# A change to a kernel

A Trainium2 kernel in Tile. Each change is traced through the code before it is run; then its result is given, and at the end why.

## The inputs

From the reference program:

~~~python
D_MODEL = 1024
BATCH = 1
SEQ = 1024
DEPTH = 1
DEC_BATCH = 1
DEC_SEQ = 64
PAST_LEN = 1024
CHUNK = 64
EPS = 1e-6
NEG_INF = -1e30
RET_HEADS = 4
RET_DK = 256
RET_DV = D_MODEL // RET_HEADS
ROPE_BASE = 10000.0
SWA_HEADS = 16
SWA_KV_HEADS = 2
SWA_GROUP = SWA_HEADS // SWA_KV_HEADS
SWA_HD = 64
WINDOW = 128
WIN_CHUNKS = WINDOW // CHUNK
REL_BUCKETS = 32
REL_MAX_DIST = 128
N_MEM = 256
MEM_HEADS = 4
MEM_HD = D_MODEL // MEM_HEADS
D_FF = -(-(8 * D_MODEL) // (3 * 256)) * 256
SPLIT_SIZES = (RET_HEADS * RET_DK, RET_HEADS * RET_DK, RET_HEADS * RET_DV, RET_HEADS * RET_DV,
               SWA_HEADS * SWA_HD, SWA_KV_HEADS * SWA_HD, SWA_KV_HEADS * SWA_HD, D_MODEL, D_MODEL)
SPLIT_OFFS = tuple(int(o) for o in np.cumsum(SPLIT_SIZES)[:-1])
D_IN = sum(SPLIT_SIZES)
kernel_name = 'hybrid_retention_swa_stream_step'
~~~

The reference program's inputs, by name, type and shape:

~~~text
x_prompt: float32 [1, 1024, 1024]
x_sample: float32 [1, 64, 1024]
cache_ret_state: float32 [1, 1, 4, 256, 256]
cache_swa_k: float32 [1, 1, 128, 2, 64]
cache_swa_v: float32 [1, 1, 128, 2, 64]
cache_mem_k: float32 [1, 1, 256, 4, 256]
cache_mem_v: float32 [1, 1, 256, 4, 256]
mem_prompt: float32 [1, 256, 1024]
rel_bias: float32 [32, 16]
g_attn: float32 [1, 1024]
w_in: float32 [1, 1024, 7424]
w_ret_out: float32 [1, 1024, 1024]
w_swa_out: float32 [1, 1024, 1024]
w_mix_out: float32 [1, 1024, 1024]
swa_sinks: float32 [1, 16]
g_cross: float32 [1, 1024]
g_mem: float32 [1, 1024]
w_cq: float32 [1, 1024, 1024]
w_mk: float32 [1, 1024, 1024]
w_mv: float32 [1, 1024, 1024]
w_co: float32 [1, 1024, 1024]
g_ffn: float32 [1, 1024]
w_gate: float32 [1, 1024, 2816]
w_up: float32 [1, 1024, 2816]
w_down: float32 [1, 2816, 1024]
g_final: float32 [1024]
~~~

## The kernel

This version passes the check below. Parts that the changes do not touch are left out, as marked.

~~~python
import math
from contextlib import ExitStack
import numpy as np
import concourse.bacc as bacc
import concourse.bass as bass
import concourse.tile as tile
from concourse import mybir
from concourse.bass_utils import run_bass_kernel_spmd
F32 = mybir.dt.float32
F32R = mybir.dt.float32r
AF = mybir.ActivationFunctionType
ALU = mybir.AluOpType
# ... lines 13 to 15 left out
P = 128
D = 1024
KT = D // P
SEQ = 1024
SMP = 64
T = SEQ + SMP
CH = ((0, 384), (384, 384), (768, 320))
CQ = ((0, 256), (256, 256), (512, 256), (768, 320))
BLK = 256
NBLK = SEQ // BLK
H = 4
# ... lines 27 to 33 stand in the diff
KC = SEQ + P + SMP
def shape_constants():
    f32 = np.float32
    half = 128
    inv = f32(10000.0) ** (-np.arange(half, dtype=f32) / f32(half))
    ang = np.arange(T, dtype=f32)[None, :] * inv[:, None]
    rope = np.stack([np.cos(ang), np.sin(ang)], axis=1).astype(f32)
    lg = np.log(1.0 - 2.0 ** (-5.0 - np.arange(H, dtype=np.float64)))
    j = np.arange(BLK)[:, None]
# ... lines 43 to 45 left out
    dmask = np.zeros((H, P, 2 * BLK + SMP), f32)
    gdec = np.zeros((H, P, BLK), f32)
    kdec = np.zeros((P, H, 3), f32)
    decay = np.zeros((H, 2), np.float64)
    for h in range(H):
# ... lines 51 to 64 left out
    onehot = np.zeros((32, 256), f32)
    onehot[bucket, np.arange(255)] = 1.0
    return {
        "c_rope": rope,
        "c_dmask": dmask,
        "c_gdec": gdec,
        "c_kdec": kdec,
        "c_onehot": onehot,
        "c_ident": np.eye(P, dtype=f32),
# ... lines 74 to 80 stand in the diff
        self.nc, self.tc, self.io, self.decay = nc, tc, io, decay
    def load(self, out, in_):
        self.nc.sync.dma_start(out, in_)
    def store(self, out, in_):
        self.nc.sync.dma_start(out, in_)
    def split(self, src, hi, lo):
        self.nc.scalar.copy(hi, src)
        self.nc.vector.tensor_tensor(out=lo, in0=src, in1=hi.bitcast(F32), op=ALU.subtract)
    def unit(self, src, shape):
        n = int(np.prod(shape))
        raw = self.wp.tile([P, 1024], F32, tag="wraw", bufs=2, name="wraw")
        self.load(raw[:, :n], src)
        hi = self.wp.tile([P, 1024], F32R, tag="whi", bufs=3, name="whi")
        lo = self.wp.tile([P, 1024], F32R, tag="wlo", bufs=3, name="wlo")
        self.split(raw[:, :n], hi[:, :n], lo[:, :n])
        r = lambda t: t[:, :n].rearrange("p (a b) -> p a b", a=shape[0])
        return r(hi), r(lo)
    def mm3(self, ps, wh, wl, xh, xl, start, stop):
        mm = self.nc.tensor.matmul
        mm(ps, wh, xh, start=start, stop=False)
        mm(ps, wh, xl, start=False, stop=False)
        mm(ps, wl, xh, start=False, stop=stop)
    def dense(self, unit, xs, c0, n, k0=0):
        ps = self.pd.tile([P, 512], F32, tag="d", name="pd")
        wh, wl = unit
        nk = len(xs)
        for k in range(nk):
            self.mm3(ps[:, :n], wh[:, k0 + k, :], wl[:, k0 + k, :],
                     xs[k][:, 0, c0:c0 + n], xs[k][:, 1, c0:c0 + n], k == 0, k == nk - 1)
        return ps[:, :n]
    def gained(self, dst, c0, n, src, g, k):
        nc = self.nc
        hi, lo = dst[:, 0, c0:c0 + n], dst[:, 1, c0:c0 + n]
        nc.scalar.mul(hi, src, g[:, k:k + 1])
        nc.vector.scalar_tensor_tensor(lo, src, g[:, k:k + 1], hi.bitcast(F32), ALU.mult, ALU.subtract)
    def add_square(self, acc, src, first, pool, n):
        nc = self.nc
        if first:
            nc.scalar.activation(acc, src, AF.Square)
        else:
# ... lines 121 to 138 stand in the diff
            cp = ctx.enter_context(tc.tile_pool(name="const", bufs=1))
            self.wp = ctx.enter_context(tc.tile_pool(name="weights", bufs=2))
            self.pd = ctx.enter_context(tc.tile_pool(name="pd", bufs=3, space=PSUM))
# ... lines 142 to 171 stand in the diff
    def start_phase(self):
        nc, tc, io = self.nc, self.tc, self.io
        with ExitStack() as ctx:
            sp = ctx.enter_context(tc.tile_pool(name="sp", bufs=2))
            s1 = ctx.enter_context(tc.tile_pool(name="s1", bufs=1))
            g_mem = self.gains[:, 4, :]
            mraw = s1.tile([P, KT, NMEM], F32, name="mraw")
# ... lines 179 to 200 stand in the diff
                    ps = self.pd.tile([P, 512], F32, tag="d", name="pmv")
                    for k in range(KT):
                        wh, wl = us[k // 4]
                        x = ms[:, k, :, t * P:(t + 1) * P]
                        self.mm3(ps[:, :256], x[:, 0], x[:, 1], wh[:, k % 4, :], wl[:, k % 4, :],
                                 k == 0, k == KT - 1)
                    o = sp.tile([P, 256], F32, tag="mo", name="mv_o")
# ... lines 208 to 225 stand in the diff
            self.ra = ctx.enter_context(tc.tile_pool(name="ra", bufs=1))
            self.pr = ctx.enter_context(tc.tile_pool(name="pr", bufs=1, space=PSUM))
            cs = self.ra.tile([P, 2, T], F32, name="cs")
            self.load(cs, io["c_rope"])
            for i in range(2):
                nc.vector.tensor_tensor(out=cs[:, i, :], in0=cs[:, i, :], in1=self.rstd, op=ALU.mult)
            kdec = self.ra.tile([P, H, 3], F32, name="kdec")
            self.load(kdec, io["c_kdec"])
            for h in range(H):
                v, vs = self.project_v(h)
                k = self.project_rope(io["w_k"], h, cs, "k")
                q = self.project_rope(io["w_q"], h, cs, "q")
                self.retention(h, q, k, v, vs, kdec)
            self.project_gate("w_rg", 0, self.ra)
    def project_v(self, h):
        nc, io = self.nc, self.io
# ... lines 242 to 260 stand in the diff
                else:
                    vs = self.ra.tile([P, 256], F32, tag="vs", bufs=2, name="vs")
                    nc.scalar.mul(vs[SMP:], ps[SMP:, :256], self.rtok[SMP:, t:t + 1])
            if b < NBLK:
                blocks.append(vb)
        return blocks, vs
    def project_rope(self, w, h, cs, tag):
        nc = self.nc
        us = [self.unit(w[2 * h + i], (KT, P)) for i in range(2)]
        out = []
        for c0, n in CQ:
            a = self.dense(us[0], self.xs, c0, n)
            b = self.dense(us[1], self.xs, c0, n)
            o = self.ra.tile([P, 2, 320], F32, tag=tag, bufs=5, name=tag)
            ta = self.ra.tile([P, 2, 320], F32, tag="ropea", bufs=1, name="ropea")
            tb = self.ra.tile([P, 2, 320], F32, tag="ropeb", bufs=1, name="ropeb")
            tab = cs[:, :, c0:c0 + n]
            bc = lambda x: x.unsqueeze(1).broadcast_to([P, 2, n])
            nc.vector.tensor_tensor(out=ta[:, :, :n], in0=bc(a), in1=tab, op=ALU.mult)
            nc.vector.tensor_tensor(out=tb[:, :, :n], in0=bc(b), in1=tab, op=ALU.mult)
            nc.vector.tensor_tensor(out=o[:, 0, :n], in0=ta[:, 0, :n], in1=tb[:, 1, :n], op=ALU.subtract)
            nc.vector.tensor_tensor(out=o[:, 1, :n], in0=ta[:, 1, :n], in1=tb[:, 0, :n], op=ALU.add)
            out.append(o)
        return out
    def retention(self, h, q, k, v, vs, kdec):
        nc, io = self.nc, self.io
        mm = nc.tensor.matmul
        ra, pr = self.ra, self.pr
        dm = ra.tile([P, 2 * BLK + SMP], F32, tag="dm", bufs=1, name="dm")
        self.load(dm, io["c_dmask"][h])
        gd = ra.tile([P, BLK], F32, tag="gd", bufs=1, name="gd")
        self.load(gd, io["c_gdec"][h])
        g256, g64 = float(self.decay[h][0]), float(self.decay[h][1])
        state = st = None
        for b in range(NBLK):
            qf, kf, vb = q[b][:, :, :BLK], k[b][:, :, :BLK], v[b]
            qs = ra.tile([P, 2, 2, BLK], F32R, tag="qs", bufs=1, name="qs")
            ks = ra.tile([P, 2, 2, BLK], F32R, tag="ks", bufs=1, name="ks")
# ... lines 299 to 342 left out
            if b < NBLK - 1:
                st = ra.tile([P, 2, 2, BLK], F32R, tag="st", bufs=1, name="st")
                self.split(state, st[:, 0], st[:, 1])
            self.ret_out(h, po, gd, b * BLK, BLK)
        self.store(io["o_rsp"][h].rearrange("(t p) e -> p t e", p=P), state)
        qf, kf = q[3][:, :, BLK:BLK + SMP], k[3][:, :, BLK - SMP:BLK + SMP]
        s0 = ra.tile([P, 2, BLK], F32, tag="state", bufs=2, name="s0")
        self.load(s0, io["cstate"][h].rearrange("(t p) e -> p t e", p=P))
        pk = pr.tile([P, 2, BLK], F32, tag="tr", bufs=2, name="pks")
        for dt in range(2):
            nc.tensor.transpose(pk[:, 0, dt * P:(dt + 1) * P], kf[:, dt, :], self.ident)
        kt = ra.tile([P, BLK], F32, tag="kts", bufs=1, name="kts")
        nc.vector.tensor_scalar(kt[SMP:], pk[SMP:, 0, :], kdec[SMP:, h, 2:3], None, ALU.mult)
        pss = pr.tile([P, 2, BLK], F32, tag="s", bufs=1, name="psss")
        for dt in range(2):
            mm(pss[:, 0, :SMP], kf[:, dt, :], qf[:, dt, :], start=dt == 0, stop=dt == 1)
        sf = ra.tile([P, SMP], F32, tag="sfs", bufs=1, name="sfs")
        nc.vector.tensor_tensor(out=sf[SMP:], in0=pss[SMP:, 0, :SMP], in1=dm[SMP:, 2 * BLK:], op=ALU.mult)
        po = pr.tile([P, 2, BLK], F32, tag="o", bufs=1, name="pos")
        for et in range(2):
            es = slice(et * P, (et + 1) * P)
            for dt in range(2):
                mm(po[:, et, :SMP], s0[:, dt, es], qf[:, dt, :], start=dt == 0, stop=False)
            mm(po[:, et, :SMP], vs[SMP:, es], sf[SMP:], start=False, stop=True)
        pkv = pr.tile([P, 2, BLK], F32, tag="kv", bufs=1, name="pkvs")
        for dt in range(2):
            mm(pkv[:, dt, :], kt[SMP:, dt * P:(dt + 1) * P], vs[SMP:], start=True, stop=True)
        new = ra.tile([P, 2, BLK], F32, tag="state", bufs=2, name="states")
        nc.vector.scalar_tensor_tensor(new, s0, g64, pkv, ALU.mult, ALU.add)
        self.store(io["o_rss"][h].rearrange("(t p) e -> p t e", p=P), new)
        self.ret_out(h, po, gd, SEQ, SMP)
    def ret_out(self, h, po, gd, c0, n):
        nc, ra = self.nc, self.ra
        o = ra.tile([P, 2, BLK], F32, tag="o", bufs=1, name="ret_o")
        sq = ra.tile([P, 2, BLK], F32, tag="osq", bufs=1, name="ret_sq")
        bc = lambda x: x.unsqueeze(1).broadcast_to([P, 2, n])
        nc.vector.tensor_tensor(out=o[:, :, :n], in0=po[:, :, :n], in1=bc(gd[:, :n]), op=ALU.mult)
        nc.scalar.activation(sq[:, :, :n], o[:, :, :n], AF.Square)
        pn = self.pr.tile([P, 2, BLK], F32, tag="tr", bufs=2, name="pn")
# ... lines 382 to 389 stand in the diff
        nc, io = self.nc, self.io
        for m in range(KT):
            u = self.unit(io[w][m], (KT, P))
            for c0, n in CH:
                ps = self.dense(u, self.xs, c0, n)
                o = pool.tile([P, 384], F32, tag="gout", bufs=2, name="gout")
                nc.vector.tensor_tensor(out=o[:, :n], in0=ps, in1=self.rstd[:, c0:c0 + n], op=ALU.mult)
                self.store(self.d_gate[idx][m, :, c0:c0 + n], o[:, :n])
    def swa_phase(self):
        nc, tc, io = self.nc, self.tc, self.io
        with ExitStack() as ctx:
            sc = ctx.enter_context(tc.tile_pool(name="sc", bufs=1))
# ... lines 402 to 416 stand in the diff
                for e in range(2):
                    head = 2 * pr + e
                    src = self.d_rb[head, 63:63 + 64 * 255].rearrange("(i c) -> i c", c=255)[:, :NKEY]
                    self.load(bias[e * 64:(e + 1) * 64, pr, :], src)
            for e in range(2):
                src = io["sinks"].rearrange("o (a b) -> o a b", b=2)[:, :, e].broadcast_to([64, NPAIR])
                self.load(sinks[e * 64:(e + 1) * 64, :], src)
            kT = sc.tile([P, KC], F32, name="kT")
            vT = sc.tile([P, KC], F32, name="vT")
            qT = sc.tile([P, 17, KT, 64], F32, name="qT")
            self.load(kT[:, SEQ:SEQ + P], io["ckT"])
            self.load(vT[:, SEQ:SEQ + P], io["cvT"])
            for w, dst in (("w_sk", kT), ("w_sv", vT)):
                u = self.unit(io[w], (KT, P))
                for c0, n in CH:
                    ps = self.dense(u, self.xs, c0, n)
                    m = min(n, SEQ - c0)
                    nc.vector.tensor_tensor(out=dst[:, c0:c0 + m], in0=ps[:, :m], in1=self.rstd[:, c0:c0 + m], op=ALU.mult)
                    if m < n:
                        nc.vector.tensor_tensor(out=dst[:, SEQ + P:KC], in0=ps[:, m:n], in1=self.rstd[:, SEQ:T], op=ALU.mult)
            for src, o in ((kT, "o_sk"), (vT, "o_sv")):
                self.store(io[o][0], src[:, SEQ - P:SEQ])
                self.store(io[o][1], src[:, SEQ + SMP:KC])
            vtok = []
            for off in (0, 64):
                tiles = []
                for t in range((KC - off + P - 1) // P):
# ... lines 444 to 446 left out
                    nc.tensor.transpose(pt[:n, :P], vT[:, lo:lo + n], self.ident)
                    vt = sc.tile([P, P], F32, name=f"vt{off}_{t}")
                    nc.scalar.copy(vt[:n, :], pt[:n, :P])
                    tiles.append(vt)
                vtok.append(tiles)
            for m in range(KT):
                u = self.unit(io["w_sq"][m], (KT, P))
# ... lines 454 to 459 left out
            for c in range(17):
# ... lines 461 to 465 left out
                for kv in range(2):
# ... lines 467 to 478 left out
                    nc.vector.tensor_scalar(nm, nm, -1.0, None, ALU.mult)
                    den = sw.tile([P, 4], F32, tag="den", name="den")
                    es = sw.tile([P, 4], F32, tag="es", name="es")
                    nc.vector.tensor_tensor(out=es, in0=sinks[:, pairs], in1=nm, op=ALU.add)
                    for i in range(4):
                        nc.scalar.activation(t[:, i, :nk], t[:, i, :nk], AF.Exp, bias=nm[:, i:i + 1],
                                             accum_out=den[:, i:i + 1])
                    nc.scalar.activation(es, es, AF.Exp)
                    nc.vector.tensor_tensor(out=den, in0=den, in1=es, op=ALU.add)
                    nc.vector.reciprocal(den, den)
                    for i in range(4):
                        nc.vector.tensor_scalar(t[:, i, :nk], t[:, i, :nk], den[:, i:i + 1], None, ALU.mult)
                    parts = []
                    for k0 in range(0, nk, P):
                        n = min(P, nk - k0)
                        pp = pw.tile([P, 512], F32, tag=f"pt{len(parts)}", name="pp")
                        for i in range(4):
                            nc.tensor.transpose(pp[:n, i * P:(i + 1) * P], t[:, i, k0:k0 + n], self.ident)
# ... lines 497 to 501 left out
                        off = ks + k0
                        parts.append((vtok[(off // 64) % 2][off // P], pT, n))
                    for i, (vt, pT, n) in enumerate(parts):
                        mm(po[rows, :], vt[:n, rows], pT[:n, :], start=i == 0, stop=i == len(parts) - 1)
                if c % 2 == 0:
                    osb = sw.tile([P, KT, 2, 64], F32, tag="osb", name="osb")
                nc.vector.tensor_copy(osb[:, :, c % 2, :], po.rearrange("p (m q) -> p m q", q=64))
                if c % 2 == 1 or c == 16:
                    n = 128 if c % 2 == 1 else 64
                    c0 = (c // 2) * P
                    self.store(self.d_swa[:, :, c0:c0 + n].rearrange("m p c -> p m c"),
                               osb.rearrange("p m a q -> p m (a q)")[:, :, :n])
            self.project_gate("w_ga", 1, sw)
# ... lines 515 to 525 stand in the diff
                    a, g = ld(), ld()
                    self.load(a[:, :n], self.d_ret[k, :, c0:c0 + n])
                    self.load(g[:, :n], self.d_gate[0][k, :, c0:c0 + n])
# ... lines 529 to 586 stand in the diff
        with ExitStack() as ctx:
            cp = ctx.enter_context(tc.tile_pool(name="cp", bufs=1))
            pc = ctx.enter_context(tc.tile_pool(name="pc", bufs=1, space=PSUM))
            t2 = lambda name: cp.tile([P, 2, 256], F32, tag="t2", bufs=4, name=name)
            outs = [None] * H
            def small_softmax(ps, rows, units, p):
                nm = cp.tile([P, 2], F32, tag="nm", bufs=2, name="cnm")
                den = cp.tile([P, 2], F32, tag="den", bufs=2, name="cden")
                nc.vector.tensor_reduce(nm[:rows, :units], ps[:rows, :units, :], AX.X, ALU.max)
                nc.vector.tensor_scalar(nm[:rows, :units], nm[:rows, :units], -1.0 / 16, None, ALU.mult)
                for i in range(units):
                    nc.scalar.activation(p[:rows, i, :], ps[:rows, i, :], AF.Exp, bias=nm[:rows, i:i + 1], scale=1.0 / 16,
                                         accum_out=den[:rows, i:i + 1])
                nc.vector.reciprocal(den[:rows, :units], den[:rows, :units])
                for i in range(units):
                    nc.vector.tensor_scalar(p[:rows, i, :], p[:rows, i, :], den[:rows, i:i + 1], None, ALU.mult)
            def attend(h):
                us = [self.unit(io["w_cq"][2 * h + i], (KT, P)) for i in range(2)]
                hl = []
                for src in (self.d_mk, self.d_mv):
                    raw = t2("mraw")
                    self.load(raw, src[h])
                    s = cp.tile([P, 2, 2, 256], F32R, tag=f"m{len(hl)}", bufs=1, name="mkv")
                    self.split(raw, s[:, 0], s[:, 1])
                    hl.append(s)
                mk, mv = hl
                outs[h] = self.ring_tiles(2, "co")
                for c0, n in CQ:
                    ps = [self.dense(us[i], self.xs, c0, n) for i in range(2)]
                    qf = t2("qf")
                    for i in range(2):
                        nc.vector.tensor_tensor(out=qf[:, i, :], in0=ps[i][:, :256], in1=self.rstd[:, c0:c0 + 256], op=ALU.mult)
                    qs = cp.tile([P, 2, 2, 256], F32R, tag="qs", bufs=2, name="cqs")
                    self.split(qf, qs[:, 0], qs[:, 1])
                    if n > 256:
                        qsm = cp.tile([P, 2, SMP], F32, tag="qsm", bufs=1, name="qsm")
# ... lines 623 to 625 left out
                    for t in range(2):
                        for dt in range(2):
                            q = qs[:, :, dt, t * P:(t + 1) * P]
                            self.mm3(pss[:, t, :], q[:, 0], q[:, 1], mk[:, 0, dt, :], mk[:, 1, dt, :], dt == 0, dt == 1)
                    p = t2("p")
                    small_softmax(pss, P, 2, p)
                    pt = pc.tile([P, 2, 256], F32, tag="t", bufs=1, name="cpt")
                    for kt in range(2):
                        for t in range(2):
                            nc.tensor.transpose(pt[:, kt, t * P:(t + 1) * P], p[:, t, kt * P:(kt + 1) * P], self.ident)
                    pT = cp.tile([P, 2, 2, 256], F32R, tag="pT", bufs=1, name="cpT")
                    self.split(pt, pT[:, 0], pT[:, 1])
                    po = pc.tile([P, 2, 256], F32, tag="o", bufs=2, name="cpo")
                    for dt in range(2):
                        dd = slice(dt * P, (dt + 1) * P)
                        for kt in range(2):
                            self.mm3(po[:, dt, :], mv[:, 0, kt, dd], mv[:, 1, kt, dd], pT[:, 0, kt, :], pT[:, 1, kt, :],
                                     kt == 0, kt == 1)
                    for dt in range(2):
                        o = outs[h][dt]
                        self.split(po[:, dt, :], o[:, 0, c0:c0 + 256], o[:, 1, c0:c0 + 256])
                ck, cv = t2("ck"), t2("cv")
                self.load(ck, io["cmkT"][h])
                self.load(cv, io["cmv"][h])
                pss = pc.tile([P, 2, 256], F32, tag="s", bufs=2, name="csss")
                for dt in range(2):
                    mm(pss[:SMP, 0, :], qsm[:, dt, :], ck[:, dt, :], start=dt == 0, stop=dt == 1)
                p = t2("ps")
                small_softmax(pss, SMP, 1, p)
                pt = pc.tile([P, 2, 256], F32, tag="t", bufs=1, name="cpts")
                for kt in range(2):
                    nc.tensor.transpose(pt[:, kt, :SMP], p[:SMP, 0, kt * P:(kt + 1) * P], self.ident[:SMP, :SMP])
                pT = cp.tile([P, 2, SMP], F32, tag="pTs", bufs=1, name="cpTs")
                nc.vector.tensor_copy(pT, pt[:, :, :SMP])
                po = pc.tile([P, 2, 256], F32, tag="o", bufs=2, name="cpos")
                for dt in range(2):
                    for kt in range(2):
                        mm(po[:, dt, :SMP], cv[:, kt, dt * P:(dt + 1) * P], pT[:, kt, :], start=kt == 0, stop=kt == 1)
# ... lines 664 to 692 stand in the diff
        with ExitStack() as ctx:
            fp = ctx.enter_context(tc.tile_pool(name="ff", bufs=2))
# ... lines 695 to 710 stand in the diff
                        pu = self.dense(uu, self.xs, c0, n)
                        a = fp.tile([P, 384], F32, tag="a", name="fa")[:, :n]
                        b = fp.tile([P, 384], F32, tag="b", name="fb")[:, :n]
                        nc.vector.tensor_tensor(out=a, in0=pg, in1=r, op=ALU.mult)
                        nc.scalar.activation(a, a, AF.Silu)
# ... lines 716 to 744 stand in the diff
    return np.ascontiguousarray(w.reshape(k // P, P, m // P, P).transpose(2, 1, 0, 3))
def halves(w):
    k, m = w.shape
    return np.ascontiguousarray(w.reshape(2, 4, P, m // 256, 256).transpose(3, 0, 2, 1, 4))
def kernel(**inputs):
    a = {k: np.asarray(v) for k, v in inputs.items()}
    consts, decay = shape_constants()
    arr = dict(consts)
    x = np.concatenate([a["x_prompt"][0], a["x_sample"][0]], axis=0)
    arr["xT"] = np.ascontiguousarray(x.T).reshape(KT, P, T)
    arr["memT"] = np.ascontiguousarray(a["mem_prompt"][0].T.reshape(KT, P, NMEM).transpose(1, 0, 2))
    gains = np.stack([a["g_attn"][0], a["g_cross"][0], a["g_ffn"][0], a["g_final"], a["g_mem"][0]])
    arr["g_all"] = np.ascontiguousarray(gains.reshape(5, KT, P).transpose(2, 0, 1))
# ... lines 758 to 764 left out
    arr["w_sq"] = tiles(part[4].reshape(D, 2, 8, 64).transpose(0, 2, 1, 3).reshape(D, D))
# ... lines 766 to 769 left out
    arr["w_ret_out"] = tiles(a["w_ret_out"][0])
    arr["w_swa_out"] = tiles(a["w_swa_out"][0].reshape(2, 8, 64, D).transpose(1, 0, 2, 3).reshape(D, D))
    for n in ("w_mix_out", "w_cq", "w_mk", "w_co", "w_gate", "w_up", "w_down"):
        arr[n] = tiles(a[n][0])
    arr["w_mv"] = halves(a["w_mv"][0])
    arr["rel_bias"] = a["rel_bias"]
    arr["sinks"] = a["swa_sinks"]
    arr["cstate"] = a["cache_ret_state"][0, 0]
    arr["ckT"] = a["cache_swa_k"][0, 0].reshape(P, P).T
    arr["cvT"] = a["cache_swa_v"][0, 0].reshape(P, P).T
    arr["cmkT"] = a["cache_mem_k"][0, 0].transpose(1, 2, 0).reshape(H, 2, P, NMEM).transpose(0, 2, 1, 3)
    arr["cmv"] = a["cache_mem_v"][0, 0].reshape(2, P, H, 256).transpose(2, 1, 0, 3)
    arr = {k: np.ascontiguousarray(v) for k, v in arr.items()}
    nc = bacc.Bacc("TRN2", target_bir_lowering=False, num_devices=1)
    io = {k: nc.dram_tensor(k, v.shape, mybir.dt.from_np(v.dtype), kind="ExternalInput").ap() for k, v in arr.items()}
    outs = {
# ... lines 786 to 788 left out
    for k, s in outs.items():
        io[k] = nc.dram_tensor(k, s, F32, kind="ExternalOutput").ap()
# ... lines 791 to 804 left out
~~~

## The check

Each version is built for the chip and then run in the instruction-level simulator with its race detector on. The run must end, and the outputs must be finite and agree with the reference within bounds. A version can fail by a data race, a semaphore race, a deadlock, NaN or inf, wrong values, a read of memory that it has not written, or a refusal by the build. The simulator fills memory that was never written with NaN and refuses most reads of bytes that still belong to an earlier tile. Tile gives a tile its slot at its first write; tiles of one tag take their slots in the order in which the code first writes them, while other ready work may be reordered; a deadlock over slots is found when the kernel is built.

## Change 1, to the kernel above

~~~diff
--- before.py
+++ after.py
@@ -27,7 +27,7 @@
 NMEM = 256
 DFF = 2816
 FT = DFF // P
-GROUPS = (7, 7, 6, 2)
+GROUPS = (8, 8, 6)
 EPS = 1e-6
 NPAIR = 8
 NKEY = 192
@@ -74,7 +74,7 @@
     }, decay
 def build(nc, io, decay):
     ctx = ExitStack()
-    with tile.TileContext(nc) as tc, ctx:
+    with tile.TileContext(nc, schedule_with_timeline_sim=True) as tc, ctx:
         Kernel(nc, tc, io, decay).run()
 class Kernel:
     def __init__(self, nc, tc, io, decay):
@@ -121,18 +121,28 @@
             sq = pool.tile([P, 384], F32, tag="sq", bufs=1, name="sq")
             nc.scalar.activation(sq[:, :n], src, AF.Square)
             nc.vector.tensor_tensor(out=acc, in0=acc, in1=sq[:, :n], op=ALU.add)
-    def to_rstd(self, acc, n, count):
+    def rsqrt(self, out, ps, count, pool, tag):
         nc = self.nc
+        shape = list(out.shape)
+        v = pool.tile(shape, F32, tag=tag + "v", bufs=1, name="rs_v")
+        t = pool.tile(shape, F32, tag=tag + "t", bufs=1, name="rs_t")
+        nc.vector.tensor_scalar(v, ps, 1.0 / count, EPS, ALU.mult, ALU.add)
+        nc.scalar.activation(out, v, AF.Sqrt)
+        nc.vector.reciprocal(out, out)
+        nc.vector.tensor_tensor(out=t, in0=out, in1=out, op=ALU.mult)
+        nc.vector.scalar_tensor_tensor(t, t, -0.5, v, ALU.mult, ALU.mult)
+        nc.vector.scalar_tensor_tensor(out, t, 1.5, out, ALU.add, ALU.mult)
+    def to_rstd(self, acc, n, count, pool):
         ps = self.pd.tile([P, 512], F32, tag="d", name="pn")
-        nc.tensor.matmul(ps[:, :n], self.ones, acc, start=True, stop=True)
-        nc.scalar.activation(acc, ps[:, :n], AF.Sqrt, bias=self.eps, scale=1.0 / count)
-        nc.vector.reciprocal(acc, acc)
-    def token_rstd(self, out, acc, n_tok, col):
-        nc = self.nc
+        self.nc.tensor.matmul(ps[:, :n], self.ones, acc, start=True, stop=True)
+        self.rsqrt(acc, ps[:, :n], count, pool, f"n{n}")
+    def token_rstd(self, out, acc, starts, pool):
+        nt = len(starts)
         ps = self.pd.tile([P, 512], F32, tag="d", name="pt")
-        nc.tensor.matmul(ps[:n_tok, :2], acc, self.ones[:, :2], start=True, stop=True)
-        nc.scalar.activation(out[:n_tok, col:col + 1], ps[:n_tok, :1], AF.Sqrt, bias=self.eps[:n_tok], scale=1.0 / D)
-        nc.vector.reciprocal(out[:n_tok, col:col + 1], out[:n_tok, col:col + 1])
+        pv = ps[:, :2 * nt].rearrange("p (t two) -> p t two", two=2)
+        for i, t0 in enumerate(starts):
+            self.nc.tensor.matmul(pv[:, i, :], acc[:, t0:t0 + P], self.ones[:, :2], start=True, stop=True)
+        self.rsqrt(out, pv[:, :, 0], D, pool, f"t{nt}")
     def run(self):
         nc, tc, io = self.nc, self.tc, self.io
         with ExitStack() as ctx:
@@ -142,30 +152,28 @@
             dp = ctx.enter_context(tc.tile_pool(name="scratch", bufs=1, space=DRAM))
             self.ident = cp.tile([P, P], F32, name="ident")
             self.ones = cp.tile([P, P], F32, name="ones")
-            self.eps = cp.tile([P, 1], F32, name="eps")
             self.gains = cp.tile([P, 5, KT], F32, name="gains")
             self.load(self.gains, io["g_all"])
-            self.load(self.ident, io["c_ident"])
             nc.vector.memset(self.ones, 1.0)
-            nc.vector.memset(self.eps, EPS)
             self.rstd = cp.tile([P, T], F32, name="rstd")
             self.d_mk = dp.tile([H, P, 2, NMEM], F32, name="d_mk")
             self.d_mv = dp.tile([H, P, 2, NMEM], F32, name="d_mv")
             self.d_ret = dp.tile([KT, P, T], F32, name="d_ret")
             self.d_swa = dp.tile([KT, P, T], F32, name="d_swa")
             self.d_gate = [dp.tile([KT, P, T], F32, name=f"d_gate{i}") for i in range(3)]
+            self.d_mix = dp.tile([KT, P, T], F32, name="d_mix")
+            self.d_h = [dp.tile([KT, P, T], F32, name=f"d_h{i}") for i in range(4)]
             self.d_rb = dp.tile([16, 64 * 256], F32, name="d_rb")
             with ExitStack() as actx:
-                xp = actx.enter_context(tc.tile_pool(name="xg", bufs=1))
-                ap = actx.enter_context(tc.tile_pool(name="acst", bufs=1))
+                xp = actx.enter_context(tc.tile_pool(name="xg", bufs=1, side="right"))
+                ap = actx.enter_context(tc.tile_pool(name="acst", bufs=1, side="right"))
                 self.xs = [xp.tile([P, 2, T], F32R, name=f"xg{k}") for k in range(KT)]
                 self.rtok = ap.tile([P, 9], F32, name="rtok")
                 self.start_phase()
                 self.retention_phase()
                 self.swa_phase()
             with ExitStack() as bctx:
-                self.ring = bctx.enter_context(tc.tile_pool(name="ring", bufs=12))
-                self.fp = bctx.enter_context(tc.tile_pool(name="fp", bufs=8))
+                self.ring = bctx.enter_context(tc.tile_pool(name="ring", bufs=16))
                 self.merge_phase()
                 self.cross_phase()
                 self.ffn_phase()
@@ -179,22 +187,24 @@
             ms = s1.tile([P, KT, 2, NMEM], F32R, name="ms")
             macc = s1.tile([P, NMEM], F32, name="macc")
             mtok = s1.tile([P, 2], F32, name="mtok")
-            self.load(mraw, io["memT"])
+            for k in range(0, KT, 2):
+                self.load(mraw[:, k:k + 2, :], io["memT"][:, k:k + 2, :])
+            u0 = self.unit(io["w_mk"][0], (KT, P))
             for k in range(KT):
                 self.gained(ms[:, k], 0, NMEM, mraw[:, k, :], g_mem, k)
+            mlist = [ms[:, k] for k in range(KT)]
+            p0 = self.dense(u0, mlist, 0, NMEM)
             for k in range(KT):
                 self.add_square(macc, mraw[:, k, :], k == 0, sp, NMEM)
-            for t in range(2):
-                self.token_rstd(mtok, macc[:, t * P:(t + 1) * P], P, t)
-            self.to_rstd(macc, NMEM, D)
-            mlist = [ms[:, k] for k in range(KT)]
+            self.token_rstd(mtok, macc, (0, P), s1)
+            self.to_rstd(macc, NMEM, D, s1)
             for m in range(KT):
-                u = self.unit(io["w_mk"][m], (KT, P))
-                ps = self.dense(u, mlist, 0, NMEM)
+                ps = p0 if m == 0 else self.dense(self.unit(io["w_mk"][m], (KT, P)), mlist, 0, NMEM)
                 o = sp.tile([P, NMEM], F32, tag="mo", name="mk_o")
                 nc.vector.tensor_tensor(out=o, in0=ps, in1=macc, op=ALU.mult)
                 self.store(self.d_mk[m // 2, :, m % 2, :], o)
                 self.store(io["o_mk"][m], o)
+            self.load(self.ident, io["c_ident"])
             for h in range(H):
                 us = [self.unit(io["w_mv"][h, i], (4, 256)) for i in range(2)]
                 for t in range(2):
@@ -208,18 +218,30 @@
                     nc.scalar.mul(o, ps[:, :256], mtok[:, t:t + 1])
                     self.store(self.d_mv[h, :, t, :], o)
                     self.store(io["o_mv"][t * P:(t + 1) * P, h * 256:(h + 1) * 256], o)
+            table = s1.tile([32, 16], F32, name="table")
+            onehot = s1.tile([32, 256], F32, name="onehot")
+            self.load(table, io["rel_bias"])
+            self.load(onehot, io["c_onehot"])
+            pb = self.pd.tile([P, 512], F32, tag="d", name="pb")
+            nc.tensor.matmul(pb[:16, :256], table, onehot, start=True, stop=True)
+            rb = s1.tile([16, 256], F32, name="rb")
+            nc.vector.tensor_copy(rb, pb[:16, :256])
+            self.store(self.d_rb.rearrange("h (i c) -> h i c", c=256), rb.unsqueeze(1).broadcast_to([16, 64, 256]))
             g = self.gains[:, 0, :]
             for k in range(KT):
-                xr = sp.tile([P, T], F32, tag="xr", name="xr")
+                xr = sp.tile([P, T], F32, tag="xr", bufs=3, name="xr")
                 self.load(xr, io["xT"][k])
                 for c0, n in CH:
                     self.gained(self.xs[k], c0, n, xr[:, c0:c0 + n], g, k)
-                    self.add_square(self.rstd[:, c0:c0 + n], xr[:, c0:c0 + n], k == 0, sp, n)
-            for t in range(9):
-                t0 = min(t * P, T - P)
-                self.token_rstd(self.rtok, self.rstd[:, t0:t0 + P], P, t)
+                if k == 0:
+                    nc.gpsimd.tensor_tensor(out=self.rstd, in0=xr, in1=xr, op=ALU.mult)
+                else:
+                    sq = sp.tile([P, T], F32, tag="xsq", name="xsq")
+                    nc.gpsimd.tensor_tensor(out=sq, in0=xr, in1=xr, op=ALU.mult)
+                    nc.gpsimd.tensor_tensor(out=self.rstd, in0=self.rstd, in1=sq, op=ALU.add)
+            self.token_rstd(self.rtok, self.rstd, [min(t * P, T - P) for t in range(9)], s1)
             for c0, n in CH:
-                self.to_rstd(self.rstd[:, c0:c0 + n], n, D)
+                self.to_rstd(self.rstd[:, c0:c0 + n], n, D, s1)
     def retention_phase(self):
         nc, tc, io = self.nc, self.tc, self.io
         with ExitStack() as ctx:
@@ -242,19 +264,19 @@
         us = [self.unit(io["w_v"][h, i], (4, 256)) for i in range(2)]
         blocks, vs = [], None
         for b in range(NBLK + 1):
-            ps = self.pd.tile([P, 512], F32, tag="d", name="pv")
             if b < NBLK:
                 vb = self.ra.tile([P, 2, 2, 256], F32R, tag="v", bufs=4, name="vb")
             for tt in range(2 if b < NBLK else 1):
                 t = 2 * b + tt
+                ps = self.pd.tile([P, 512], F32, tag="d", name="pv")
                 for k in range(KT):
                     wh, wl = us[k // 4]
                     t0 = t * P if b < NBLK else T - P
                     x = [self.xs[k][:, i, t0:t0 + P] for i in range(2)]
-                    self.mm3(ps[:, tt * 256:(tt + 1) * 256], x[0], x[1], wh[:, k % 4, :], wl[:, k % 4, :],
+                    self.mm3(ps[:, :256], x[0], x[1], wh[:, k % 4, :], wl[:, k % 4, :],
                              k == 0, k == KT - 1)
                 if b < NBLK:
-                    src, r = ps[:, tt * 256:(tt + 1) * 256], self.rtok[:, t:t + 1]
+                    src, r = ps[:, :256], self.rtok[:, t:t + 1]
                     nc.scalar.mul(vb[:, 0, tt, :], src, r)
                     nc.vector.scalar_tensor_tensor(vb[:, 1, tt, :], src, r, vb[:, 0, tt, :].bitcast(F32),
                                                    ALU.mult, ALU.subtract)
@@ -382,8 +404,7 @@
         for et in range(2):
             nc.tensor.matmul(pn[:, 0, :n], self.ones, sq[:, et, :n], start=et == 0, stop=et == 1)
         rn = ra.tile([P, BLK], F32, tag="rn", bufs=1, name="rn")
-        nc.scalar.activation(rn[:, :n], pn[:, 0, :n], AF.Sqrt, bias=self.eps, scale=1.0 / 256)
-        nc.vector.reciprocal(rn[:, :n], rn[:, :n])
+        self.rsqrt(rn[:, :n], pn[:, 0, :n], 256, ra, f"h{n}")
         nc.vector.tensor_tensor(out=o[:, :, :n], in0=o[:, :, :n], in1=bc(rn[:, :n]), op=ALU.mult)
         self.store(self.d_ret[2 * h:2 * h + 2, :, c0:c0 + n].rearrange("t p c -> p t c"), o[:, :, :n])
     def project_gate(self, w, idx, pool):
@@ -402,15 +423,6 @@
             sw = ctx.enter_context(tc.tile_pool(name="sw", bufs=2))
             pw = ctx.enter_context(tc.tile_pool(name="pw", bufs=1, space=PSUM))
             mm = nc.tensor.matmul
-            table = sc.tile([32, 16], F32, name="table")
-            onehot = sc.tile([32, 256], F32, name="onehot")
-            self.load(table, io["rel_bias"])
-            self.load(onehot, io["c_onehot"])
-            pb = self.pd.tile([P, 512], F32, tag="d", name="pb")
-            mm(pb[:16, :256], table, onehot, start=True, stop=True)
-            rb = sc.tile([16, 256], F32, name="rb")
-            nc.vector.tensor_copy(rb, pb[:16, :256])
-            self.store(self.d_rb.rearrange("h (i c) -> h i c", c=256), rb.unsqueeze(1).broadcast_to([16, 64, 256]))
             bias = sc.tile([P, NPAIR, NKEY], F32, name="bias")
             sinks = sc.tile([P, NPAIR], F32, name="sinks")
             for pr in range(NPAIR):
@@ -515,11 +527,23 @@
             self.project_gate("w_gb", 2, sw)
     def ring_tiles(self, n, what):
         return [self.ring.tile([P, 2, T], F32R, tag="ring", name=f"{what}{k}") for k in range(n)]
+    def m_major(self, units, chunks, tail=3):
+        n = len(units)
+        head = n - tail
+        for m in range(head):
+            u = units[m]()
+            for c in chunks:
+                yield m, u, c
+        us = [units[m]() for m in range(head, n)]
+        for c in chunks:
+            for m in range(head, n):
+                yield m, us[m - head], c
     def merge_phase(self):
         nc, tc, io = self.nc, self.tc, self.io
         with ExitStack() as ctx:
             bp = ctx.enter_context(tc.tile_pool(name="bp", bufs=2))
             ld = lambda: bp.tile([P, 384], F32, tag="ld", bufs=8, name="ld")
+            unit = lambda w: [lambda m=m: self.unit(io[w][m], (KT, P)) for m in range(KT)]
             rets = self.ring_tiles(KT, "ret")
             for c0, n in CH:
                 for k in range(KT):
@@ -529,58 +553,44 @@
                     nc.scalar.activation(g[:, :n], g[:, :n], AF.Silu)
                     nc.vector.tensor_tensor(out=a[:, :n], in0=a[:, :n], in1=g[:, :n], op=ALU.mult)
                     self.split(a[:, :n], rets[k][:, 0, c0:c0 + n], rets[k][:, 1, c0:c0 + n])
-            mix = []
-            for m in range(KT):
-                u = self.unit(io["w_ret_out"][m], (KT, P))
-                mx = self.fp.tile([P, T], F32, tag="f", name="mix")
-                mix.append(mx)
-                for c0, n in CH:
-                    g = ld()
-                    self.load(g[:, :n], self.d_gate[1][m, :, c0:c0 + n])
-                    nc.scalar.activation(g[:, :n], g[:, :n], AF.Sigmoid)
-                    ps = self.dense(u, rets, c0, n)
-                    nc.vector.tensor_tensor(out=mx[:, c0:c0 + n], in0=ps, in1=g[:, :n], op=ALU.mult)
+            for m, u, (c0, n) in self.m_major(unit("w_ret_out"), CH):
+                g = ld()
+                self.load(g[:, :n], self.d_gate[1][m, :, c0:c0 + n])
+                nc.scalar.activation(g[:, :n], g[:, :n], AF.Sigmoid)
+                ps = self.dense(u, rets, c0, n)
+                nc.vector.tensor_tensor(out=g[:, :n], in0=ps, in1=g[:, :n], op=ALU.mult)
+                self.store(self.d_mix[m, :, c0:c0 + n], g[:, :n])
             swas = self.ring_tiles(KT, "swa")
             for c0, n in CH:
                 for k in range(KT):
                     a = ld()
                     self.load(a[:, :n], self.d_swa[k, :, c0:c0 + n])
                     self.split(a[:, :n], swas[k][:, 0, c0:c0 + n], swas[k][:, 1, c0:c0 + n])
-            mixs = []
-            for m in range(KT):
-                u = self.unit(io["w_swa_out"][m], (KT, P))
-                for c0, n in CH:
-                    g = ld()
-                    self.load(g[:, :n], self.d_gate[2][m, :, c0:c0 + n])
-                    nc.scalar.activation(g[:, :n], g[:, :n], AF.Sigmoid)
-                    ps = self.dense(u, swas, c0, n)
-                    nc.vector.tensor_tensor(out=g[:, :n], in0=ps, in1=g[:, :n], op=ALU.mult)
-                    mx = mix[m][:, c0:c0 + n]
-                    nc.vector.tensor_tensor(out=mx, in0=mx, in1=g[:, :n], op=ALU.add)
             mixs = self.ring_tiles(KT, "mix")
-            for m in range(KT):
-                for c0, n in CH:
-                    self.split(mix[m][:, c0:c0 + n], mixs[m][:, 0, c0:c0 + n], mixs[m][:, 1, c0:c0 + n])
-            self.h = []
-            self.xs = None
-            hs = []
-            for m in range(KT):
-                u = self.unit(io["w_mix_out"][m], (KT, P))
-                h = self.fp.tile([P, T], F32, tag="f", name="h")
-                self.h.append(h)
-                x2 = self.ring_tiles(1, "xc")[0]
-                hs.append(x2)
-                for c0, n in CH:
-                    x = ld()
-                    self.load(x[:, :n], io["xT"][m, :, c0:c0 + n])
-                    ps = self.dense(u, mixs, c0, n)
-                    hc = h[:, c0:c0 + n]
-                    nc.vector.tensor_tensor(out=hc, in0=ps, in1=x[:, :n], op=ALU.add)
-                    self.gained(x2, c0, n, hc, self.gains[:, 1, :], m)
-                    self.add_square(self.rstd[:, c0:c0 + n], hc, m == 0, bp, n)
-            for c0, n in CH:
-                self.to_rstd(self.rstd[:, c0:c0 + n], n, D)
-            self.xs = hs
+            for m, u, (c0, n) in self.m_major(unit("w_swa_out"), CH):
+                g, a = ld(), ld()
+                self.load(g[:, :n], self.d_gate[2][m, :, c0:c0 + n])
+                self.load(a[:, :n], self.d_mix[m, :, c0:c0 + n])
+                nc.scalar.activation(g[:, :n], g[:, :n], AF.Sigmoid)
+                ps = self.dense(u, swas, c0, n)
+                nc.vector.tensor_tensor(out=g[:, :n], in0=ps, in1=g[:, :n], op=ALU.mult)
+                nc.vector.tensor_tensor(out=a[:, :n], in0=a[:, :n], in1=g[:, :n], op=ALU.add)
+                self.split(a[:, :n], mixs[m][:, 0, c0:c0 + n], mixs[m][:, 1, c0:c0 + n])
+            self.xs = self.ring_tiles(KT, "xc")
+            for m, u, (c0, n) in self.m_major(unit("w_mix_out"), CH):
+                x = ld()
+                self.load(x[:, :n], io["xT"][m, :, c0:c0 + n])
+                ps = self.dense(u, mixs, c0, n)
+                self.residual(m, c0, n, ps, x[:, :n], 0, 1, self.xs[m], bp)
+    def residual(self, m, c0, n, ps, x, h_out, g, xs, pool):
+        nc = self.nc
+        nc.vector.tensor_tensor(out=x, in0=ps, in1=x, op=ALU.add)
+        self.store(self.d_h[h_out][m, :, c0:c0 + n], x)
+        acc = self.rstd[:, c0:c0 + n]
+        self.gained(xs, c0, n, x, self.gains[:, g, :], m)
+        self.add_square(acc, x, m == 0, pool, n)
+        if m == KT - 1:
+            self.to_rstd(acc, n, D, pool)
     def cross_phase(self):
         nc, tc, io = self.nc, self.tc, self.io
         mm = nc.tensor.matmul
@@ -664,29 +674,16 @@
                 for dt in range(2):
                     o = outs[h][dt]
                     self.split(po[:, dt, :SMP], o[:, 0, SEQ:T], o[:, 1, SEQ:T])
-            def partial(hp, last):
-                xs = outs[hp] + outs[hp + 1]
-                for m in range(KT):
-                    u = self.unit(io["w_co"][m, :, hp * 2:hp * 2 + 4, :], (4, P))
-                    if last:
-                        x2 = self.ring_tiles(1, "xf")[0]
-                        nxt.append(x2)
-                    for c0, n in CH:
-                        ps = self.dense(u, xs, c0, n)
-                        hc = self.h[m][:, c0:c0 + n]
-                        nc.vector.tensor_tensor(out=hc, in0=ps, in1=hc, op=ALU.add)
-                        if last:
-                            self.gained(x2, c0, n, hc, self.gains[:, 2, :], m)
-                            self.add_square(self.rstd[:, c0:c0 + n], hc, m == 0, cp, n)
-            nxt = []
-            attend(0)
-            attend(1)
-            partial(0, False)
-            attend(2)
-            attend(3)
-            partial(2, True)
-            for c0, n in CH:
-                self.to_rstd(self.rstd[:, c0:c0 + n], n, D)
+            for h in range(H):
+                attend(h)
+            xs = sum(outs, [])
+            nxt = self.ring_tiles(KT, "xf")
+            units = [lambda m=m: self.unit(io["w_co"][m], (KT, P)) for m in range(KT)]
+            for m, u, (c0, n) in self.m_major(units, CH):
+                x = cp.tile([P, 2, 256], F32, tag="t2", bufs=4, name="hx").rearrange("p a b -> p (a b)")[:, :n]
+                self.load(x, self.d_h[0][m, :, c0:c0 + n])
+                ps = self.dense(u, xs, c0, n)
+                self.residual(m, c0, n, ps, x, 1, 2, nxt[m], cp)
             self.xs = nxt
     def ffn_phase(self):
         nc, tc, io = self.nc, self.tc, self.io
@@ -695,16 +692,12 @@
             f0 = 0
             for gi, g in enumerate(GROUPS):
                 last = gi == len(GROUPS) - 1
-                hid = []
+                hid = self.ring_tiles(g, "hid")
                 for i in range(g):
                     f = f0 + i
                     ug = self.unit(io["w_gate"][f], (KT, P))
                     uu = self.unit(io["w_up"][f], (KT, P))
-                    if i < 4:
-                        ht = self.ring_tiles(1, "hid")[0]
-                    else:
-                        ht = fp.tile([P, 2, T], F32R, tag="hid", bufs=3, name="hidx")
-                    hid.append(ht)
+                    ht = hid[i]
                     for c0, n in CH:
                         r = self.rstd[:, c0:c0 + n]
                         pg = self.dense(ug, self.xs, c0, n)
@@ -716,29 +709,28 @@
                         nc.vector.tensor_tensor(out=b, in0=pu, in1=r, op=ALU.mult)
                         nc.vector.tensor_tensor(out=b, in0=a, in1=b, op=ALU.mult)
                         self.split(b, ht[:, 0, c0:c0 + n], ht[:, 1, c0:c0 + n])
-                if not last:
-                    for m in range(KT):
-                        u = self.unit(io["w_down"][m, :, f0:f0 + g, :], (g, P))
-                        for c0, n in CH:
-                            ps = self.dense(u, hid, c0, n)
-                            hc = self.h[m][:, c0:c0 + n]
-                            nc.vector.tensor_tensor(out=hc, in0=ps, in1=hc, op=ALU.add)
-                else:
-                    us = []
-                    for q in range(2):
-                        us.append(self.unit(io["w_down"][4 * q:4 * q + 4, :, f0:f0 + g, :].rearrange("m p k c -> p m (k c)"), (4 * g, P)))
-                    for c0, n in CH:
-                        acc = self.rstd[:, c0:c0 + n]
-                        for m in range(KT):
-                            ps = self.dense(us[m // 4], hid, c0, n, k0=(m % 4) * g)
-                            hc = self.h[m][:, c0:c0 + n]
-                            nc.vector.tensor_tensor(out=hc, in0=ps, in1=hc, op=ALU.add)
-                            self.add_square(acc, hc, m == 0, fp, n)
-                        self.to_rstd(acc, n, D)
-                        for m in range(KT):
-                            hc = self.h[m][:, c0:c0 + n]
-                            nc.vector.scalar_tensor_tensor(hc, hc, self.gains[:, 3, m:m + 1], acc, ALU.mult, ALU.mult)
-                            self.store(io["o_y"][m, :, c0:c0 + n], hc)
+                units = [lambda m=m: self.unit(io["w_down"][m, :, f0:f0 + g, :], (g, P)) for m in range(KT)]
+                if last:
+                    final = [self.ring.tile([P, 2, T], F32, tag="ring", name=f"fin{k}") for k in range(KT // 2)]
+                for m, u, (c0, n) in self.m_major(units, CH):
+                    if last:
+                        x = final[m // 2][:, m % 2, c0:c0 + n]
+                    else:
+                        x = fp.tile([P, 384], F32, tag="hx", bufs=4, name="fx")[:, :n]
+                    self.load(x, self.d_h[gi + 1][m, :, c0:c0 + n])
+                    ps = self.dense(u, hid, c0, n)
+                    nc.vector.tensor_tensor(out=x, in0=ps, in1=x, op=ALU.add)
+                    if not last:
+                        self.store(self.d_h[gi + 2][m, :, c0:c0 + n], x)
+                        continue
+                    acc = self.rstd[:, c0:c0 + n]
+                    self.add_square(acc, x, m == 0, fp, n)
+                    if m == KT - 1:
+                        self.to_rstd(acc, n, D, fp)
+                        for k in range(KT):
+                            y = final[k // 2][:, k % 2, c0:c0 + n]
+                            nc.vector.scalar_tensor_tensor(y, y, self.gains[:, 3, k:k + 1], acc, ALU.mult, ALU.mult)
+                            self.store(io["o_y"][k, :, c0:c0 + n], y)
                 f0 += g
 def tiles(w):
     k, m = w.shape
~~~

### Trace

1. Hunks in order.
- `GROUPS` becomes (8, 8, 6), sum 22 = FT; the scheduler gets a new option.
- `rsqrt` is new, with tiles tag+"v", tag+"t", bufs=1; `token_rstd` packs nt outputs into one "d" PSUM tile.
- `run`: `eps` removed, `ident` load moved, DRAM `d_mix`, `d_h[0..3]` added; ring 12 to 16, pool `fp` (8 x [P,T]) removed.
- `start_phase`: `p0` is computed early and held; the `d_rb` build moves here; x squares move to GpSimd, `xr` bufs=3, `xsq` new.
- `project_v`: one PSUM tile per tt.
- `ret_out`: `rsqrt` in `ra`, tags h256, h64.
- `m_major` holds 3 units at once (tags `whi`/`wlo` bufs=3, `wraw` bufs=2).
- merge, cross, ffn: residual through DRAM, ring tiles taken 8 at a time.

2. `rsqrt` arithmetic. v = ps/count + EPS, y = 1/sqrt(v), t = -0.5·y²·v, out = (t + 1.5)·y: one Newton step. Each instruction has at most one PSUM input, and all operands start at partition 0. In `to_rstd`, `acc` is read by the matmul and overwritten by Sqrt only after v, which depends on that matmul. Values are right.

3. `token_rstd`. Nine matmuls with `start=True` write columns 0:2 … 16:18 of one bank. The Trainium skill, "PSUM — Partial Sum Buffer", says such a matmul clears bits and not data; nothing accumulates here, so all nine results stay. `pv[:, :, 0]` is [P,9] like `rtok`; the last start is min(1024, 960) = 960. `mtok` is [P,2] with nt=2.

4. Does holding `p0` exhaust "d" (3 slots)? p0 takes slot 1, "pt" slot 2, "pn" slot 3. p0 is read by `in0=ps, in1=macc` after `to_rstd`, which already has its slot. The m=1 dense takes slot 2 once "pt" has been read into `v`. p0's group sits in its own bank, so the other `start=True` matmuls leave its bits alone. No cycle.

5. Moved writers. `ident` is loaded in `start_phase`, and first read by a transpose in `retention`. `d_rb` is stored before `swa_phase` reads it. `self.rstd` is written whole at k==0 on GpSimd, SBUF operands only; its chain of adds uses the same partitions and Tile tracks it. No printed line still reads `self.eps`; the left-out lines are not judged.

6. `project_v`: each tile has one group on `ps[:, :256]`; for b=4, `ps[SMP:, :256]` is the tile just written. Closed.

7. `m_major` weights. Head m=0..4 go one at a time; tail units 5, 6, 7 need three `whi` slots, which the head units free once their matmuls finish. `wraw` is released after each split. Chunk order for a fixed c is 0..4, then 5, 6, 7, so `add_square` starts at m==0 and `to_rstd` follows m==7. In cross, the next units come after `attend(3)` has ended with its two. Three live at most.

8. Ring in merge (16 slots). rets 8; swas 8 → 16. mixs[0] needs a ret slot; rets are freed when the w_ret_out matmuls end, which depend on nothing later. xc[0] needs a swa slot, freed after all w_swa_out matmuls; those matmuls' evacuations write mixs, which own the ret slots. Tag "ld" has 8 slots and each tile is consumed within its iteration. No cycle.

9. Ring in cross. xc 8 + co 8 = 16. `nxt[0]` needs an xc slot; xc is last read by `attend(3)`'s dense, earlier. `rstd` is overwritten at m==0 after `attend`'s reads in program order. `hx` in tag t2 is 512 floats, sliced to 384 or 320. `xs = sum(outs, [])` gives k = 2h+dt, the order the old `hp*2:hp*2+4` slice used.

10. Ring in ffn. gi=0: xf 8 + hid 8 = 16. gi=1: hid tiles take slots freed when gi=0's down matmuls end; those need no ring slot. gi=2: xf 8 + hid 6 = 14, plus 4 `final` = 18. Can `final[2]` get a slot? It is first written at m=4; xf is last read by the gate/up dense of f=21, traced before any down work and not dependent on `final`. xf frees 8 slots, so 6 + 4 = 10 live. `final` F32 [P,2,T] is 8704 B, the slot size. Closed by that release.

11. `d_h` indices. merge writes 0; cross reads 0, writes 1; gi=0 reads 1, writes 2; gi=1 reads 2, writes 3; gi=2 reads 3. All chunks match CH. `w_down` slices 0:8, 8:16, 16:22 give n = 1024, 1024, 768 ≤ 1024. In the last group `rstd` is overwritten after all gate reads; at m==7 for chunk c, `final` holds all eight rows of c.

12. SBUF, second half, per partition. const 512+512+160+4352 = 5536; weights 8×4096 = 32768; ring 16×8704 = 139264; base 177568. Before: 12×8704 + 8×4352 = 139264, the same. The Trainium skill, "SBUF — State Buffer", gives about 208 KiB usable, 212992 B, leaving 35424.
- bp: ld 12288, sq 1536, n384 3072, n320 2560 = 19456. Fits.
- cross `cp`: t2 8192, m0+m1 8192, qs 8192, pT 4096, qsm+pTs 1024, sq 1536, rsqrt 5632, nm/den about 128 = 36992. That exceeds 35424 by about 1.5 KiB.

13. Recount of cross. t2: 2×256×4 = 2048 ×4 = 8192. m0, m1: 2×2×256×4 = 4096 each. qs 4096×2. pT 4096. qsm 512, pTs 512. sq 384×4 = 1536. Old sum with small tags: 8192+8192+8192+4096+1024+1536+128 = 31360; total 208928 with `eps` aside, under 212992 by 4064. New tags from `self.to_rstd(acc, n, D, pool)` with pool=`cp`: n384v, n384t 1536 each, n320v, n320t 1280 each = 5632. New total 177568+31360+5632 = 214560 > 212992 by 1568. The passing version sat with exactly these other tiles, consistent with the limit; the growth passes it. The same page says 224 KiB active (229376) with 16 KiB reserved for descriptor scratch, so the limit binds if that reserve applies; the page gives it only as approximate.

14. Other phases. ffn: a, b 6144, hx 6144, sq 1536, rsqrt 5632 = 19456, fits. start: base 38304 + xg 69632 + mraw 8192 + ms 16384 + xr 13056 + xsq 8704 + small tiles under 16 KiB, fits. Retention grows by 2048+512 = 2560 B; its total cannot be formed from printed lines. `side="right"` and the scheduler option: the Trainium skill does not say.

15. Weighing. Dataflow, slots and values close everywhere. The one fault followed to the end is the cross-phase sum, 214560 B against 212992 B, met at build time before any run. It rests on the 16 KiB reserve; without it the version would pass. The forecast is a refusal for lack of SBUF space.

Verdict before the run: the build refuses it (chance of passing: 42 in 100).

### Result

The version was refused by the build.

~~~text
ValueError: Not enough space for pool "cp" with 36.125 kb per partition, max_allocated=0 in MemoryType.SB. There was 34.4375 kb per partition left
  Pool allocated at kernel.py:598
  line 783, in kernel: build(nc, io, decay)
  line 78, in build: Kernel(nc, tc, io, decay).run()
  line 148, in run: with ExitStack() as ctx:
~~~

## Trying a fix

Step 13 found it: its 36992 B is the message's 36.125 kb for "cp"; 34.4375 kb, 35264 B, were left, 1728 B too few. `f"n{n}"` gives each width its own slots; one shared tag returns 2560 B. `f"h{n}"` repeats the slip.

~~~diff
--- before.py
+++ after.py
@@ -136,5 +136,5 @@
         ps = self.pd.tile([P, 512], F32, tag="d", name="pn")
         self.nc.tensor.matmul(ps[:, :n], self.ones, acc, start=True, stop=True)
-        self.rsqrt(acc, ps[:, :n], count, pool, f"n{n}")
+        self.rsqrt(acc, ps[:, :n], count, pool, "rsn")
     def token_rstd(self, out, acc, starts, pool):
         nt = len(starts)
@@ -405,5 +405,5 @@
             nc.tensor.matmul(pn[:, 0, :n], self.ones, sq[:, et, :n], start=et == 0, stop=et == 1)
         rn = ra.tile([P, BLK], F32, tag="rn", bufs=1, name="rn")
-        self.rsqrt(rn[:, :n], pn[:, 0, :n], 256, ra, f"h{n}")
+        self.rsqrt(rn[:, :n], pn[:, 0, :n], 256, ra, "rsh")
         nc.vector.tensor_tensor(out=o[:, :, :n], in0=o[:, :, :n], in1=bc(rn[:, :n]), op=ALU.mult)
         self.store(self.d_ret[2 * h:2 * h + 2, :, c0:c0 + n].rearrange("t p c -> p t c"), o[:, :, :n])
~~~

Slots of one tag take the largest tile's size, so `cp` falls to 34432 B, 832 B under the space left. With bufs=1 the next width waits for the previous `rsqrt`, whose readers need nothing later, so no cycle arises. Retention also saves 512 B, though its total rests on left-out lines. A fault hidden behind the refusal, in the new slot orders or schedule, is the main remaining risk; a pass is likelier than not. Chance of passing: 77 in 100.

The patched version passed the check.

The run confirms that the patch cures the fault, and that the rest of the change passes the check; it was not run on a chip. It keeps all the tiles. What it gives up is overlap: with bufs=1, `rsqrt` calls of different widths in one pool now share slots. The `f"h{n}"` edit is not proven alone. "one shared tag": there are two, for `v` and `t`. `f"t{nt}"` in `s1` has the same form, with tiny tiles.

## Why change 1 failed

A pool takes its slots summed over its tags, and that sum must fit in the SBUF still free, as the message shows; the slots of one tag are sized to its largest tile. Before the change `to_rstd` worked in `acc` alone and allocated no SBUF tile, so no caller's pool paid for it, and the other tiles of `cp` fitted.

On a chip. The build refuses this version, so no program exists and nothing reaches a chip.

The trace in hindsight. Steps 12 and 13 decided it: the total for `cp` is exact. The 36992 B that the try credits to step 13 is printed in step 12; step 13 gives its parts, 31360 and 5632.

The free space was overstated by 160 B. Step 12, "leaving 35424": the message gives 35264. Step 12, "by about 1.5 KiB", and step 13, "by 1568": the excess is 1728 B. Step 13, "by 4064": 35264 − 31360 = 3904, `eps` aside. Step 15, "against 212992 B", repeats the same limit, 160 B too high. The base of 177568 plus 35264 gives 212832, just under the approximate 208 KiB of the Trainium skill, "SBUF — State Buffer"; the message does not place the 160 B.

Step 1, "ring tiles taken 8 at a time": `attend` takes 2 at a time, and the last group takes 6 and then 4 for `final`.

The result settles step 15's doubt: the limit binds near 208 KiB, not 224. That step 5's first read of `ident` is a transpose rests on left-out lines; that it lies in `retention` does not. The patched version keeps the arithmetic and the ring order of steps 2, 3 and 8 to 11, and its pass bears them out in the check.

To carry over. When a helper starts allocating scratch tiles in the caller's pool, count the slots of each distinct tag, at that tag's largest tile, in every pool passed to it; a tag built from the width counts once per distinct width. Add up the fullest phase in bytes against about 208 KiB per partition.
